# A change to a kernel

A Trainium2 kernel in raw Bass. Each change is traced through the code before it is run; then its result is given, and at the end why.

## The inputs

From the reference program:

~~~python
D_MODEL = 1024
BATCH = 1
SEQ = 256
DEPTH = 2
CHUNK = 64
Q_BLOCK = 128
N_MEM = 256
H_A = 4
DQK_A = 64
DV_A = 2 * DQK_A
H_B = 4
DH_B = 64
LEFT_CHUNKS = 8
REL_MAX = 128
H_C = 4
DH_C = 64
H_IDX = 8
D_IDX = 64
TOPK_MAX = 256
D_MIX = H_A * DV_A + H_B * DH_B + H_C * DH_C
SPLITS = (H_A * 2 * DQK_A, H_A * 2 * DQK_A, H_A * DV_A,
          H_B * DH_B, H_B * DH_B, H_B * DH_B,
          H_C * DH_C, H_C * DH_C, H_C * DH_C,
          H_IDX * D_IDX, D_IDX, H_IDX)
N_IN = sum(SPLITS)
H_X = 4
DH_X = D_MODEL // H_X
D_FF = 2816
N_EXPERTS = 8
TOP_K = 2
D_FF_E = 3584
ALPHA = (2.0 * DEPTH) ** 0.25
BETA = (8.0 * DEPTH) ** -0.25
LN_EPS = 1e-5
RMS_EPS = 1e-6
NEG_INF = -1e30
kernel_name = "hybrid_chunk_causal_diff_band_dsa_moe_encoder"
_drawn_inputs = setup_inputs
def setup_inputs(seed: int = 0) -> dict:
    key = jax.random.key(seed)
    ks = jax.random.split(key, 27)
    def nrm(k, shape, scale):
        return jax.random.normal(k, shape, jnp.float32) * scale
    n_dense = (DEPTH + 1) // 2
    n_moe = DEPTH // 2
    return {
        'x': nrm(ks[0], (BATCH, SEQ, D_MODEL), 1.0),
        'mem': nrm(ks[1], (BATCH, N_MEM, D_MODEL), 1.0),
        'w_in': nrm(ks[2], (DEPTH, D_MODEL, N_IN), D_MODEL ** -0.5),
        'lam_q1': nrm(ks[3], (DEPTH, DQK_A), 0.1),
        'lam_k1': nrm(ks[4], (DEPTH, DQK_A), 0.1),
        'lam_q2': nrm(ks[5], (DEPTH, DQK_A), 0.1),
        'lam_k2': nrm(ks[6], (DEPTH, DQK_A), 0.1),
        'diff_norm_g': 1.0 + nrm(ks[7], (DEPTH, DV_A), 0.02),
        'rel_bias': nrm(ks[8], (DEPTH, H_B, 2 * REL_MAX + 1), 0.1),
        'w_out': nrm(ks[9], (DEPTH, D_MIX, D_MODEL), D_MIX ** -0.5 * BETA),
        'ln1_g': 1.0 + nrm(ks[10], (DEPTH, D_MODEL), 0.02),
        'ln1_b': nrm(ks[11], (DEPTH, D_MODEL), 0.02),
        'xattn_wq': nrm(ks[12], (DEPTH, D_MODEL, D_MODEL), D_MODEL ** -0.5),
        'xattn_wk': nrm(ks[13], (DEPTH, D_MODEL, D_MODEL), D_MODEL ** -0.5),
        'xattn_wv': nrm(ks[14], (DEPTH, D_MODEL, D_MODEL), D_MODEL ** -0.5),
        'xattn_wo': nrm(ks[15], (DEPTH, D_MODEL, D_MODEL), D_MODEL ** -0.5 * BETA),
        'ln2_g': 1.0 + nrm(ks[16], (DEPTH, D_MODEL), 0.02),
        'ln2_b': nrm(ks[17], (DEPTH, D_MODEL), 0.02),
        'ffn_w1': nrm(ks[18], (n_dense, D_MODEL, D_FF), D_MODEL ** -0.5),
        'ffn_w3': nrm(ks[19], (n_dense, D_MODEL, D_FF), D_MODEL ** -0.5),
        'ffn_w2': nrm(ks[20], (n_dense, D_FF, D_MODEL), D_FF ** -0.5 * BETA),
        'moe_router': nrm(ks[21], (n_moe, D_MODEL, N_EXPERTS), D_MODEL ** -0.5),
        'moe_w1': nrm(ks[22], (n_moe, N_EXPERTS, D_MODEL, D_FF_E), D_MODEL ** -0.5),
        'moe_w3': nrm(ks[23], (n_moe, N_EXPERTS, D_MODEL, D_FF_E), D_MODEL ** -0.5),
        'moe_w2': nrm(ks[24], (n_moe, N_EXPERTS, D_FF_E, D_MODEL), D_FF_E ** -0.5 * BETA),
        'ln3_g': 1.0 + nrm(ks[25], (DEPTH, D_MODEL), 0.02),
        'ln3_b': nrm(ks[26], (DEPTH, D_MODEL), 0.02),
    }
def setup_inputs(seed=0):
    import zlib
    import numpy as np
    out = dict(_drawn_inputs(seed))
    spreads = {}
    factors = {'diff_norm_g': 5.533, 'rel_bias': 7.602}
    for name, (base, spread) in spreads.items():
        noise = np.random.default_rng([zlib.crc32(name.encode()), seed]).standard_normal(out[name].shape)
        drawn = base * np.exp(spread * noise) if base else spread * noise
        out[name] = __import__('jax').numpy.asarray(drawn.astype(out[name].dtype))
    for name, factor in factors.items():
        out[name] = (out[name] * factor).astype(out[name].dtype)
    return out
~~~

## The kernel

This version passes the check below. Parts that the changes do not touch are left out, as marked.

~~~python
import math
from contextlib import ExitStack
import numpy as np
import concourse.bass as bass
from concourse import mybir
P = 128
F32 = mybir.dt.float32
F32R = mybir.dt.float32r
BF16 = mybir.dt.bfloat16
I32 = mybir.dt.int32
ALU = mybir.AluOpType
ACT = mybir.ActivationFunctionType
# ... lines 13 to 22 left out
LN_EPS, RMS_EPS = 1e-5, 1e-6
# ... lines 24 to 28 left out
class Signal:
    def __init__(self, sem, per_layer, step=1):
        self.sem, self.per_layer, self.step = sem, per_layer, step
    def wait(self, eng, layer, count):
        eng.wait_ge(self.sem, layer * (self.per_layer * self.step) + count * self.step)
def after(eng, sem, count):
    eng.wait_ge(sem, count + 1)
class Order:
    def __init__(self, eng, sem):
        self.eng, self.sem, self.base, self.n = eng, sem, 0, 0
    def link(self, ins):
        self.n += 1
        ins.then_inc(self.sem, 1)
        self.eng.wait_ge(self.sem, self.base + self.n)
PLAN = [
    ("tile", "HT0", "a"), ("tile", "HT1", "v"), ("tile", "HT2", "a"), ("tile", "HT3", "v"),
    ("tile", "KI", "v"), ("tile", "QI0", "a"), ("tile", "QI1", "a"),
# ... lines 46 to 55 left out
    ("scores", "B1"), ("scores", "C1"), ("max", "B1"), ("max", "C1"), ("exp", "B1"), ("exp", "C1"),
    ("tile", "VA1", "a"), ("tile", "OA0", "v"), ("tile", "OA1", "v"),
    ("tile", "KX0", "a"), ("tile", "TB0", "a"), ("tile", "TC0", "v"),
# ... lines 59 to 66 stand in the diff
    ("tile", "VX0", "a"), ("over", 0), ("tile", "VX1", "a"), ("over", 1),
# ... lines 68 to 74 stand in the diff
TILES = [(x[1], x[2]) for x in PLAN if x[0] == "tile"]
TILE_AT = {name: i for i, (name, _) in enumerate(TILES)}
LAST = {name: "v" if who == "s" else who for name, who in TILES}
TAKEN = {w: [n for n, _ in TILES if LAST[n] == w] for w in "av"}
PARTED = [n for n, who in TILES if who == "s" or n[:2] in ("HT", "HX", "HF")]
GROUPS = [x[1] for x in PLAN if x[0] == "scores"]
PIECES = [x[1] if x[0] == "tile" else f"{x[1]}{x[2]}" for x in PLAN
          if x[0] == "acc" or x[0] == "tile" and x[1][0] in "QKV"]
PIECE_AT = {name: i for i, name in enumerate(PIECES)}
PIECE = 2048
SLOTS = 3
def through(group):
    return GROUPS.index("C0" if group == "B0" else group) + 1
def hybrid_encoder(nc, x, mem, w_in, lam_q1, lam_k1, lam_q2, lam_k2, diff_norm_g, rel_bias, w_out,
                   ln1_g, ln1_b, xattn_wq, xattn_wk, xattn_wv, xattn_wo, ln2_g, ln2_b,
                   ffn_w1, ffn_w3, ffn_w2, moe_router, moe_w1, moe_w3, moe_w2, ln3_g, ln3_b, out):
    _, SEQ, D = x.shape
    N_MEM = mem.shape[1]
    DEPTH = w_in.shape[0]
    N_IN = w_in.shape[2]
    D_FF = ffn_w1.shape[2]
    N_EXPERTS, D_FF_E = moe_w1.shape[1], moe_w1.shape[3]
    KT = D // P
    TB = SEQ // P
    ALPHA = (2.0 * DEPTH) ** 0.25
    assert (SEQ, N_MEM, D, TB, KT, DEPTH) == (256, 256, 1024, 2, 8, 2)
    HALF = D // 2
# ... lines 102 to 116 left out
    PAIRS = D_FF // (2 * P)
    assert PAIRS % 2 == 1 and PAIRS * 2 * P == D_FF
    FIRST = [0, len(PIECES) + 3 * PAIRS]
    ALL = FIRST[1] + len(PIECES)
    EXTRA = (2 * SEQ - 1) // (P + 1)
    assert EXTRA == 3 and TB == 2
    with ExitStack() as ctx:
        def sb(name, shape, dt=F32):
            return ctx.enter_context(nc.sbuf_tensor(name, shape, dt))
        def sem(name):
            return ctx.enter_context(nc.semaphore(name))
# ... lines 128 to 130 left out
        for name, n in (("RAW", SLOTS * PIECE), ("SPH", SLOTS * PIECE), ("SPL", SLOTS * PIECE),
                        ("QK", M_ALL * SEQ), ("VN", TB * D), ("KX", KT * N_MEM), ("VX", TB * D),
                        ("XTH", KT * SEQ), ("XTL", KT * SEQ), ("YMH", KT * N_MEM), ("YML", KT * N_MEM),
                        ("E", 3072), ("PT", 3072), ("H", TB * D)):
# ... lines 135 to 144 left out
        H = over("H", [P, TB, D])
# ... lines 146 to 171 left out
        st = sb("st", [P, TB, 2, 6])
        mv = sb("mv", [P, TB, 2])
        var = sb("var", [P, TB])
# ... lines 175 to 179 left out
        sums = sb("sums", [P, 8, 8])
# ... lines 181 to 235 left out
        S2H = {"a": over("S2ah", [P, PIECE], F32R, "H")[:], "b": over("S2bh", [P, PIECE], F32R, "E", PIECE)[:]}
# ... lines 237 to 258 left out
        before = sb("before", [P, P])
# ... lines 260 to 311 left out
        turned_lo = Signal(sem("turned_lo"), 12)
# ... lines 313 to 321 left out
        sum_done = Signal(sem("sum_done"), 12)
        var_ready = Signal(sem("var_ready"), 8)
        rstd_ready = Signal(sem("rstd_ready"), 8)
        norm_done = Signal(sem("norm_done"), 6)
        resid_done = Signal(sem("resid_done"), 3)
        ffn_g = sem("ffn_g")
        ffn_silu = sem("ffn_silu")
        ffn_u = sem("ffn_u")
        ffn_hidden = sem("ffn_hidden")
# ... lines 331 to 336 stand in the diff
        hi1, hi3 = by_place("hi1"), by_place("hi3")
        lo1, lo3 = by_place("lo1"), by_place("lo3")
# ... lines 339 to 372 left out
        def used(eng, g):
            layer = g >= FIRST[1]
            i = g - FIRST[layer]
            if i >= len(PIECES):
                p, part = (i - len(PIECES) + 1) // 3, (i - len(PIECES) + 1) % 3
                if i == FIRST[1] - 1:
                    eng.wait_ge(ffn_down, PAIRS)
                elif i == len(PIECES):
                    eng.wait_ge(ffn_g, 1)
                elif i == len(PIECES) + 1:
                    eng.wait_ge(ffn_u, 1)
                elif part == 0:
                    eng.wait_ge(ffn_g, p + 1)
                elif part == 1:
                    eng.wait_ge(ffn_down, p)
# ... lines 388 to 396 left out
        def is_small(g):
            return g in FIRST
# ... lines 399 to 405 left out
        def _(sp):
            for b in range(TB):
                sp.dma_start(N[:, b, :], x[0, b * P:(b + 1) * P, :]).then_inc(s_x, 16)
            def load(slot, dst, src):
                sp.dma_start(dst, src).then_inc(raw_loaded[slot], 16)
            def layer_pieces(layer):
                where = {"QI": (w_in, C_QI), "QA": (w_in, C_QA), "KA": (w_in, C_KA), "QB": (w_in, C_QB),
                         "KB": (w_in, C_KB), "VB": (w_in, C_VB), "QC": (w_in, C_QC), "KC": (w_in, C_KC),
                         "VC": (w_in, C_VC), "VA": (w_in, C_VA), "KX": (xattn_wk, 0), "VX": (xattn_wv, 0),
                         "WO": (w_out, 0), "QX": (xattn_wq, 0), "WX": (xattn_wo, 0)}
                for i, name in enumerate(PIECES):
                    g = FIRST[layer] + i
                    if g >= SLOTS:
                        sp.wait_ge(lo_done, g - SLOTS + 1)
                    if name == "KI":
# ... lines 421 to 425 left out
            def feed_forward():
                def piece(slot, w, k, held):
                    sp.wait_ge(lo_done, held)
                    dst = RAW[:, slot * PIECE:(slot + 1) * PIECE]
                    if w is ffn_w2:
                        load(slot, by_rows(dst), w[0][k, :].rearrange("(f p) n -> p f n", p=P))
                    else:
                        load(slot, by_tiles(dst), w[0][:, k].rearrange("(t p) n -> p t n", p=P))
                g = len(PIECES)
                piece(g % SLOTS, ffn_w1, slice(0, 2 * P), g - 2)
                piece((g + 1) % SLOTS, ffn_w3, slice(0, 2 * P), g - 1)
                with sp.Fori(1, PAIRS) as p:
                    now, one_before = bass.ds(p * (2 * P), 2 * P), bass.ds((p - 1) * (2 * P), 2 * P)
                    piece((g + 2) % SLOTS, ffn_w1, now, p * 3 + (g - 3))
                    piece((g + 3) % SLOTS, ffn_w2, one_before, p * 3 + (g - 2))
                    piece((g + 4) % SLOTS, ffn_w3, now, p * 3 + (g - 1))
                g = FIRST[1] - 1
                piece(g % SLOTS, ffn_w2, slice(D_FF - 2 * P, D_FF), g - 2)
# ... lines 444 to 446 left out
            def expert_weights(e, n):
                def up(c, j):
                    col = bass.ds(j * (2 * FE) + (0 if c == "a" else FE), FE)
                    after(sp, lo1[c], n * STEPS + j)
                    sp.dma_start(by_tiles(flat["R1" + c][:]), moe_w1[0, e][:, col].rearrange("(t p) n -> p t n", p=P)
                                 ).then_inc(loaded1[c], 16)
                    after(sp, lo3[c], n * STEPS + j)
                    sp.dma_start(by_tiles(flat["R3" + c][:]), moe_w3[0, e][:, col].rearrange("(t p) n -> p t n", p=P)
                                 ).then_inc(loaded3[c], 16)
# ... lines 456 to 460 left out
                up("a", 0)
                with sp.Fori(0, STEPS - 1) as j:
                    up("b", j)
                    down("a", j)
                    up("a", j + 1)
                    down("b", j)
                up("b", STEPS - 1)
# ... lines 468 to 471 left out
            sp.wait_ge(lo_done, ALL)
# ... lines 473 to 477 left out
            for b in range(TB):
                sp.dma_start(out[0, b * P:(b + 1) * P, :], H[:, b, :]).then_inc(s_out, 16)
            sp.wait_ge(s_out, 16 * TB)
        @block.gpsimd
        def _(pool):
# ... lines 483 to 489 left out
            for i, (gg, bb) in enumerate([(ln3_g, ln3_b), (ln1_g, ln1_b), (ln2_g, ln2_b)]):
                r = i * 2 * KT
                first, layers = (KT, 1) if i == 0 else (0, DEPTH)
                for rows, src in ((rows_g, gg), (rows_b, bb)):
                    pool.dma_start(rows[r + first:r + 2 * KT, :],
# ... lines 495 to 535 left out
            def to_rstd(n, layer, v, out_, width):
                var_ready.wait(pool, layer, n)
                g.tensor_tensor(out_, v, mhalf[:, 0:width], ALU.pow).then_inc(rstd_ready.sem, 1)
            for layer in range(DEPTH):
# ... lines 540 to 544 left out
                for i, (gg, bb) in enumerate(lns):
# ... lines 546 to 551 left out
                    for b in range(TB):
                        to_rstd(3 + 2 * i + b, layer, var[:, b:b + 1], rstd[:, b:b + 1], 1)
        @block.tensor
        def _(pe):
# ... lines 556 to 587 left out
            def parts(g):
                pe.wait_ge(lo_done, g + 1)
                return cut(SPH, g), cut(SPL, g)
# ... lines 591 to 605 stand in the diff
                    r = slice(b * P, (b + 1) * P)
                    for t in range(KT):
                        last = mm3(bank[:, SEQ + b * 8:SEQ + b * 8 + 8], XTH[:, t, r], XTL[:, t, r],
                                   WH[:, t, P:P + 8], WL[:, t, P:P + 8], t == 0, t == KT - 1)
                ready(last)
            def project_turned(name, g, XH, XL, layer):
                bank = begin(name, layer)
                WH, WL = [by_tiles(w) for w in parts(g)]
# ... lines 614 to 619 stand in the diff
            def rows_product(dsts, g, XH, XL):
                WH, WL = [by_tiles(w) for w in parts(g)]
# ... lines 622 to 631 left out
            def accumulate(name, layer):
# ... lines 633 to 642 left out
                for last in rows_product(dsts, FIRST[layer] + PIECE_AT[name], XTH, XTL):
                    last.then_inc(acc_ready.sem, 1)
            def group_free(group, layer):
# ... lines 646 to 655 left out
                else:
                    sum_done.wait(pe, layer, 4)
            def made(ins):
                ins.then_inc(scores_ready.sem, 1)
            def index_dots(b, layer):
                if b == 1:
                    for name in ("KI", "QI0", "QI1"):
                        taken(name, layer)
                    sum_done.wait(pe, layer, 0)
# ... lines 665 to 716 left out
            def scores_x(b, layer):
                if b == 0:
                    for name in ("QX2", "QX3", "KX3"):
# ... lines 720 to 777 left out
                    last = turn(bank[:, m * P:(m + 1) * P], N[:, b, (off + m) * P:(off + m + 1) * P])
                ready(last)
# ... lines 780 to 790 stand in the diff
                elif kind == "KX":
                    project_turned(name, g, YMH, YML, layer)
# ... lines 793 to 811 left out
            def body(layer):
                pe.wait_ge(ffn_hidden, layer * PAIRS)
                for step in PLAN:
                    kind, name = step[0], step[1]
# ... lines 816 to 818 left out
                        index_dots(name, layer)
                    elif kind == "scores":
# ... lines 821 to 837 stand in the diff
                def down(slot, split, made_, first=False, final=False):
                    pe.wait_ge(lo_done, split)
# ... lines 840 to 855 stand in the diff
                down((g + 3) % SLOTS, g + 4, 1, first=True)
                pe.wait_ge(ffn_hidden, 1)
                up((g + 4) % SLOTS, g + 5, 5, ffn_u)
                with pe.Fori(2, PAIRS) as p:
                    pe.wait_ge(ffn_silu, p)
                    up((g + 2) % SLOTS, p * 3 + g, 4, ffn_g)
                    down((g + 3) % SLOTS, p * 3 + (g + 1), p)
                    pe.wait_ge(ffn_hidden, p)
                    up((g + 4) % SLOTS, p * 3 + (g + 2), 5, ffn_u)
                g = FIRST[1] - 1
                down(g % SLOTS, g + 1, PAIRS, final=True)
            def mixture():
                pe.wait_ge(router_lo, 1)
# ... lines 869 to 874 stand in the diff
                pe.wait_ge(chosen_done, 1)
                mm(PS[:, 5, 0:8], before[:], chosen[:, 0, :], start=True, stop=True)
# ... lines 877 to 901 left out
                def up(c, which, k):
                    after(pe, (lo1 if which == 0 else lo3)[c], k + 1)
                    if which == 0:
                        after(pe, silu_done[c], k)
                    else:
                        after(pe, hidden_done[c], k)
                    WH, WL = (S1H, S1L) if which == 0 else (S3H, S3L)
                    WH, WL = by_tiles(WH[c]), by_tiles(WL[c])
                    bank = 2 + 2 * which + (c == "b")
                    for t in range(KT):
                        last = mm3(PS[:, bank, 0:FE], XGH[:, t, :], XGL[:, t, :], WH[:, t, :], WL[:, t, :],
                                   t == 0, t == KT - 1)
                    last.then_inc((g_ready if which == 0 else u_ready)[c], 1)
# ... lines 915 to 920 left out
                def down(c, k, first=False, final=False):
# ... lines 922 to 924 left out
                    for f in range(2):
                        r = slice(f * P, (f + 1) * P)
                        for half in range(2):
                            q = slice(half * HALF, (half + 1) * HALF)
                            last = mm3(PS[:, half, :], HTH[c][:, r], HTL[c][:, r], WH[:, f, q], WL[:, f, q],
                                       first and f == 0, final and f == 1)
                    last.then_inc(w2_used[c], 1)
                def start(n):
                    pe.wait_ge(gather_hi, n + 1)
                    pe.wait_ge(gather_lo, n + 1)
                    up("a", 0, n * STEPS)
                def item(n, ahead):
                    k0 = n * STEPS
                    up("a", 1, k0)
                    up("b", 0, k0)
# ... lines 940 to 945 left out
                    up("b", 1, k0)
                    pe.wait_ge(gatedT_done, n + 1)
                    down("a", k0, first=True)
                    with pe.Fori(1, STEPS) as j:
                        k = k0 + j
                        up("a", 0, k)
                        turn_hidden("b", k - 1)
                        up("a", 1, k)
                        down("b", k - 1)
                        up("b", 0, k)
                        turn_hidden("a", k)
                        up("b", 1, k)
# ... lines 958 to 964 left out
                    down("b", k, final=True)
# ... lines 966 to 969 left out
                    for i, bank in enumerate((7, 0, 1, 6)):
                        half, b = i // 2, i % 2
                        mm(PS[:, bank, :], GATEDT[:, b * P:(b + 1) * P],
                           YE[:, half * HALF:(half + 1) * HALF], start=True, stop=True
# ... lines 974 to 976 left out
                for c in "ab":
                    for signal in (g_ready, u_ready, turned_ready):
                        pe.sem_inc(signal[c], 1)
# ... lines 980 to 1025 left out
        NORM_ROW = {"HT": 0, "HX": 2, "HF": 4}
# ... lines 1027 to 1043 left out
        def _(act):
# ... lines 1045 to 1047 left out
            def split(g):
                act.wait_ge(raw_loaded[g % SLOTS], 16 * (g // SLOTS + 1))
                if g >= SLOTS:
                    used(act, g - SLOTS)
                if is_small(g):
                    for dst, src in zip(small_places(SPH, g), small_raw(g)):
                        last = high(dst, src)
                else:
                    last = high(cut(SPH, g), cut(RAW, g))
                last.then_inc(hi_done, 1)
            act.wait_ge(mem_ready, 1)
            for i in range(KT // 2):
                last = high(YMH[:, 2 * i:2 * i + 2, :].rearrange("p m t -> p (m t)"), PS[:, 1 + i, :])
# ... lines 1061 to 1067 stand in the diff
            act.wait_ge(columns_done, 3)
            act.wait_ge(dist_done, 1)
            act.wait_ge(s_table_out, 16)
# ... lines 1071 to 1105 left out
            def exps(group, layer):
                i = GROUPS.index(group)
                max_done.wait(act, layer, max(through(group), i + 1))
                for m in range(maps_of(group)):
                    last = a.activation(EV[group][:, m, :], score(group, m), ACT.Exp, bias=nmx[:, i, m:m + 1],
                                        scale=SCALE_X if group[0] == "X" else SCALE,
                                        accum_out=sums[:, i, m:m + 1])
                last.then_inc(exp_done.sem, 1)
# ... lines 1114 to 1122 stand in the diff
                        elif step[2] == "a":
                            take(name, layer)
                        elif step[2] == "s":
                            take_high(name, layer)
                    elif kind == "dots":
                        dots_ready.wait(act, layer, 2 - name)
# ... lines 1129 to 1140 stand in the diff
                    act.wait_ge(held, uses)
                    r = slice(slot * PIECE, (slot + 1) * PIECE)
                    high(SPH[:, r], RAW[:, r]).then_inc(hi_done, 1)
                def silu(p):
                    act.wait_ge(ffn_g, p + 1)
                    act.wait_ge(ffn_hidden, p)
                    a.activation(FSIL, PS[:, 4, :], ACT.Silu).then_inc(ffn_silu, 1)
                def split_hidden(p):
                    act.wait_ge(ffn_hidden, p + 1)
# ... lines 1150 to 1155 stand in the diff
                split(g + 4)
                assert (g + 2) // SLOTS == (g + 3) // SLOTS == (g + 4) // SLOTS - 1
                first = 16 * ((g + 2) // SLOTS + 1)
                with act.Fori(1, PAIRS - 1) as p:
                    silu(p)
                    split_ring((g + 2) % SLOTS, p * 16 + first, ffn_g, p + 1)
                    split_ring((g + 3) % SLOTS, p * 16 + first, ffn_down, p)
                    split_hidden(p)
                    split_ring((g + 4) % SLOTS, p * 16 + (first + 16), ffn_u, p + 1)
                silu(PAIRS - 1)
                split(FIRST[1] - 1)
# ... lines 1167 to 1173 stand in the diff
                resid_done.wait(act, 1, 2)
                for b in range(TB):
                    last = high(HRH[:, b, :], H[:, b, :])
# ... lines 1177 to 1204 left out
                def item(n, ahead):
                    k0 = n * STEPS
                    def step(c, k, last_turned, following, gates=False):
# ... lines 1208 to 1216 left out
                    step("a", k0, None, ("b", k0))
                    step("b", k0, ("a", k0), ("a", k0 + 1), gates=True)
                    with act.Fori(1, STEPS - 1) as j:
                        step("a", k0 + j, ("b", k0 + j - 1), ("b", k0 + j))
                        step("b", k0 + j, ("a", k0 + j), ("a", k0 + j + 1))
                    k = k0 + (STEPS - 1)
                    step("a", k, ("b", k - 1), ("b", k))
# ... lines 1224 to 1233 left out
                    a.activation(YE[:, 0:HALF], PS[:, 0, :], ACT.Copy).then_inc(y_act, 1)
# ... lines 1235 to 1253 left out
        def _(dve):
# ... lines 1255 to 1261 left out
            v.tensor_scalar(tail[:, P:2 * P], maskI[t8, 0:P], PT[t8, 2 * P + R - 1:2 * P + R], None,
                            ALU.add).then_inc(tail_done, 1)
# ... lines 1264 to 1276 left out
            for i in range(2):
                o.link(v.tensor_tensor(sq[:, i, :].rearrange("p (l d) -> p l d", l=DEPTH), lq[:, 2 * i],
                                       lq[:, 2 * i + 1], ALU.mult))
                last = v.tensor_reduce(lsum[:, i, :], sq[:, i, :].rearrange("p (l d) -> p l d", l=DEPTH),
                                       AX, ALU.add)
            last.then_inc(lam_ready, 1)
            dve.wait_ge(lam_exp, 1)
            for l in range(DEPTH):
                o.link(v.tensor_tensor(neglam[:, l:l + 1], lexp[:, 1, l:l + 1], lexp[:, 0, l:l + 1], ALU.subtract))
                o.link(v.tensor_scalar(neglam[:, l:l + 1], neglam[:, l:l + 1], -lam_inits[l], None, ALU.add))
            def low(dst, src, hi):
                return v.tensor_tensor(dst, src, hi, ALU.subtract)
            def split(g):
                dve.wait_ge(hi_done, g + 1)
                if is_small(g):
                    for dst, src, hi in zip(small_places(SPL, g), small_raw(g), small_places(SPH, g)):
                        last = low(dst, src, hi)
                else:
                    last = low(cut(SPL, g), cut(RAW, g), cut(SPH, g))
                last.then_inc(lo_done, 1)
            dve.wait_ge(mem_hi, 1)
            for i in range(KT // 2):
                m = slice(2 * i, 2 * i + 2)
# ... lines 1300 to 1306 stand in the diff
            dve.wait_ge(s_x, 16 * TB)
            for b in range(TB):
                o.link(v.tensor_copy(H[:, b, :], N[:, b, :]))
            setup_links = o.n
            def turned(kind, layer):
                def affine(k):
                    name = f"{kind}{k}"
                    tile_ready.wait(dve, layer, TILE_AT[name] + 1)
                    for t in range(2):
                        last = v.tensor_scalar(TURN[k][:, t * SEQ:(t + 1) * SEQ],
                                               tile_bank(name)[:, t * SEQ:(t + 1) * SEQ],
                                               column(LG, NORM_ROW[kind], layer, 2 * k + t),
                                               column(LB, NORM_ROW[kind], layer, 2 * k + t), ALU.mult, ALU.add)
                    last.then_inc(tile_taken["v"].sem, 1)
                def split_rows(k):
# ... lines 1322 to 1324 left out
                    low(lo, TURN[k], hi).then_inc(turned_lo.sem, 1)
# ... lines 1326 to 1331 left out
            def take(name, layer):
                tile_ready.wait(dve, layer, TILE_AT[name] + 1)
                bank = tile_bank(name)
                if name == "KI":
# ... lines 1336 to 1351 left out
            def select(b, part, layer):
                n = NKEYS[b]
                score, rest = isc[:, 0:n], work[:, 0:n]
                if part == 0:
                    relu_done.wait(dve, layer, 2 - b)
                    tile_taken["v"].wait(dve, layer, TAKEN["v"].index("KI") + 1)
                    selected.wait(dve, layer, b)
                    for h in range(H_IDX):
                        o.link(v.scalar_tensor_tensor(out=score, in0=DOT[b][:, place(h, H_IDX), :],
                                                      scalar=WI[:, b, h:h + 1],
                                                      in1=maskI[:, 2 * P - n:] if h == 0 else score,
                                                      op0=ALU.mult, op1=ALU.add))
# ... lines 1364 to 1382 left out
            def inverse_sums(group, layer):
# ... lines 1384 to 1386 left out
                o.link(v.reciprocal(rs[:, i, 0:n], sums[:, i, 0:n]))
                return i
            def mix_maps(b, layer):
# ... lines 1390 to 1392 left out
                o.link(v.scalar_tensor_tensor(out=mix[:], in0=pair(sums, 0), scalar=neglam[:, bass.ds(layer, 1)],
                                              in1=pair(rs, 1), op0=ALU.mult, op1=ALU.mult))
                for h in range(H_A):
                    e0, e1 = EV[group][:, h, :], EV[group][:, H_A + h, :]
                    last = v.scalar_tensor_tensor(out=e0, in0=e1, scalar=mix[:, h:h + 1], in1=e0,
                                                  op0=ALU.mult, op1=ALU.add)
                last.then_inc(probs_ready.sem, 1)
            def rows_a(b, layer):
# ... lines 1401 to 1409 left out
                o.link(v.tensor_reduce(ss[:], sq, AX, ALU.add))
                v.tensor_scalar(ss[:], ss[:], 1.0 / DV_A, RMS_EPS, ALU.mult, ALU.add).then_inc(var_ready.sem, 1)
# ... lines 1412 to 1414 left out
            def rows_bc(b, layer):
# ... lines 1416 to 1419 left out
                for g, c in (("B", 0), ("C", 256)):
# ... lines 1421 to 1424 left out
                                           ALU.mult)
                    if g == "B":
# ... lines 1427 to 1437 stand in the diff
                                ).then_inc(norm_done.sem, 1)
            def residual_sum(half, b, first, layer):
                z = H[:, b, half * HALF:(half + 1) * HALF]
                v.scalar_tensor_tensor(out=z, in0=z, scalar=ALPHA, in1=PS[:, 2 * half + b, :], op0=ALU.mult,
                                       op1=ALU.add).then_inc(sum_done.sem, 1)
            def residual_rows(o, which, layer):
                norm_done.wait(dve, layer, 2 * which + 2)
                gb_loaded.wait(dve, layer, which + 1)
                for b in range(TB):
                    o.link(v.tensor_tensor(H[:, b, :], N[:, b, :], GB[:, 0, :], ALU.mult))
# ... lines 1448 to 1462 stand in the diff
                group = f"X{b}"
                i = inverse_sums(group, layer)
                r = rs[:, i, 0:4].rearrange("p (h u) -> p h u", u=1).to_broadcast([P, 4, N_MEM])
                v.tensor_tensor(EV[group], EV[group], r, ALU.mult).then_inc(probs_ready.sem, 1)
# ... lines 1467 to 1475 stand in the diff
                        elif name[:2] == "OA":
                            rows_a(int(name[2]), layer)
# ... lines 1478 to 1480 left out
                        elif step[2] == "v":
                            take(name, layer)
                        elif step[2] == "s":
                            take_low(name, layer)
                    elif kind == "select":
                        select(name, step[2], layer)
                    elif kind == "max":
                        maxima(name, layer)
                    elif kind == "mix":
# ... lines 1490 to 1507 stand in the diff
                    dve.wait_ge(hi_done, made_)
                    r = slice(slot * PIECE, (slot + 1) * PIECE)
                    low(SPL[:, r], RAW[:, r], SPH[:, r]).then_inc(lo_done, 1)
                def hidden(p):
# ... lines 1512 to 1514 left out
                    v.tensor_tensor(FHID, FSIL, PS[:, 5, :], ALU.mult).then_inc(ffn_hidden, 1)
                    dve.wait_ge(ffn_hi, p + 1)
# ... lines 1517 to 1522 stand in the diff
                with dve.Fori(1, PAIRS - 1) as p:
                    split_ring((g + 2) % SLOTS, p * 3 + (g + 3))
                    split_ring((g + 3) % SLOTS, p * 3 + (g + 4))
                    hidden(p)
                    split_ring((g + 4) % SLOTS, p * 3 + (g + 5))
                split(FIRST[1] - 1)
# ... lines 1529 to 1544 stand in the diff
                EIGHT = slice(0, N_EXPERTS)
                o.link(v.memset(logit[:], FILL))
                o.link(v.memset(take1[:], FILL))
# ... lines 1548 to 1563 left out
                o.link(v.tensor_scalar(gw[:, :, 2:3], gw[:, :, 1:2], 1.0, None, ALU.add))
                o.link(v.reciprocal(gw[:, :, 2:3], gw[:, :, 2:3]))
                o.link(v.tensor_tensor(gw[:, :, 3:4], gw[:, :, 1:2], gw[:, :, 2:3], ALU.mult))
                for b in range(TB):
                    o.link(v.tensor_tensor(gate[:, b, :], chosen[:, b, :], gtmp[:, b, :], ALU.subtract))
                    o.link(v.tensor_scalar(gtmp[:, b, :], gtmp[:, b, :], gw[:, b, 2:3], None, ALU.mult))
                    o.link(v.scalar_tensor_tensor(out=gate[:, b, :], in0=gate[:, b, :], scalar=gw[:, b, 3:4],
                                                  in1=gtmp[:, b, :], op0=ALU.mult, op1=ALU.add))
# ... lines 1572 to 1574 left out
                o.link(v.tensor_reduce(full[:, 3:4], ctmp[:], AX, ALU.add))
                o.link(v.tensor_scalar(ctmp[:], ctmp[:], -64.0, 64.0, ALU.mult, ALU.add))
                o.link(v.tensor_tensor(cand[:], ctmp[:], iota_s[0:1, EIGHT], ALU.add))
                for j in range(EXTRA):
                    o.link(v.tensor_reduce(full[:, j:j + 1], cand[:], AX, ALU.min))
                    o.link(v.tensor_scalar(ctmp[:], cand[:], full[:, j:j + 1], 64.0, ALU.is_equal, ALU.mult))
                    o.link(v.tensor_tensor(cand[:], cand[:], ctmp[:], ALU.add))
                o.link(v.tensor_scalar(full[:, 0:EXTRA], full[:, 0:EXTRA], float(N_EXPERTS - 1), None, ALU.min))
                v.tensor_copy(fulli[:], full[:]).then_inc(table_done, 1)
                norm_done.wait(dve, DEPTH - 1, 4)
                for b in range(TB):
                    o.link(v.tensor_scalar(N[:, b, :], H[:, b, :], ALPHA, None, ALU.mult))
                dve.wait_ge(rows_hi, 1)
                for b in range(TB):
                    last = low(HRL[:, b, :], H[:, b, :], HRH[:, b, :])
                last.then_inc(rows_lo, 1)
                for c in "ab":
                    for signal in (lo1, lo3, hidden_done, turned_done):
                        dve.sem_inc(signal[c], 1)
# ... lines 1594 to 1626 left out
                def item(e, n, ahead):
                    def step(c, k, last_turned, following):
# ... lines 1629 to 1635 left out
                    step("a", k0, None, ("b", k0))
                    step("b", k0, ("a", k0), ("a", k0 + 1))
                    if ahead:
                        onehots(e + 1, n + 1, 0)
                    with dve.Fori(1, STEPS - 1) as j:
                        step("a", k0 + j, ("b", k0 + j - 1), ("b", k0 + j))
                        step("b", k0 + j, ("a", k0 + j), ("a", k0 + j + 1))
                    k = k0 + (STEPS - 1)
                    step("a", k, ("b", k - 1), ("b", k))
# ... lines 1645 to 1653 left out
                    v.tensor_copy(YE[:, HALF:D], PS[:, 1, :]).then_inc(y_dve, 1)
# ... lines 1655 to 1657 left out
                    for i, bank in enumerate((7, 0, 1, 6)):
                        half, b = i // 2, i % 2
                        z = N[:, b, half * HALF:(half + 1) * HALF]
                        dve.wait_ge(scatter_ready, n * 4 + (i + 1))
                        v.tensor_tensor(z, z, PS[:, bank, :], ALU.add).then_inc(scatter_done, 1)
# ... lines 1663 to 1678 left out
                for b in range(TB):
                    statistics(o, N, b, layer)
# ... lines 1681 to 1710 left out
~~~

## The check

Each version is built for the chip and then run in the instruction-level simulator with its race detector on. The run must end, and the outputs must be finite and agree with the reference within bounds. A version can fail by a data race, a semaphore race, a deadlock, NaN or inf, wrong values, a read of memory that it has not written, or a refusal by the build. The simulator fills memory that was never written with NaN and refuses most reads of bytes that still belong to an earlier tile.

## Change 1, to the kernel above

~~~diff
--- before.py
+++ after.py
@@ -59,8 +59,8 @@
     ("tile", "KX1", "a"), ("tile", "TB1", "a"), ("tile", "TB2", "v"), ("tile", "TC1", "a"), ("tile", "TC2", "v"),
     ("tile", "OBC0", "v"), ("tile", "OBC1", "v"),
     ("tile", "YA0", "s"), ("tile", "YB0", "s"), ("tile", "YA1", "s"), ("tile", "YB1", "s"),
-    ("acc", "WO", 0), ("acc", "WO", 1), ("acc", "WO", 2), ("acc", "WO", 3), ("sums", 0),
-    ("tile", "KX2", "a"), ("tile", "KX3", "a"), ("norm", 0),
+    ("acc", "WO", 0), ("acc", "WO", 1), ("acc", "WO", 2), ("acc", "WO", 3), ("norm", 0),
+    ("tile", "KX2", "a"), ("tile", "KX3", "a"),
     ("tile", "HX0", "a"), ("tile", "HX1", "v"), ("tile", "HX2", "a"), ("tile", "HX3", "v"),
     ("tile", "QX0", "a"), ("tile", "QX1", "a"), ("residual", 0), ("tile", "QX2", "a"), ("tile", "QX3", "a"),
     ("scores", "X0"), ("scores", "X1"), ("max", "X0"), ("max", "X1"), ("exp", "X0"), ("exp", "X1"),
@@ -68,7 +68,7 @@
     ("tile", "TX0", "a"), ("tile", "TX1", "v"), ("tile", "VX2", "a"), ("tile", "TX2", "a"), ("tile", "TX3", "v"),
     ("tile", "VX3", "a"),
     ("tile", "OX0", "s"), ("tile", "OX1", "s"), ("tile", "OX2", "s"), ("tile", "OX3", "s"),
-    ("acc", "WX", 0), ("acc", "WX", 1), ("acc", "WX", 2), ("acc", "WX", 3), ("sums", 1), ("norm", 1),
+    ("acc", "WX", 0), ("acc", "WX", 1), ("acc", "WX", 2), ("acc", "WX", 3), ("norm", 1),
     ("tile", "HF0", "a"), ("tile", "HF1", "v"), ("tile", "HF2", "a"), ("tile", "HF3", "v"),
     ("residual", 1),
 ]
@@ -331,6 +331,7 @@
         ffn_hi = sem("ffn_hi")
         ffn_lo = sem("ffn_lo")
         ffn_down = sem("ffn_down")
+        ffn_first_rows = sem("ffn_first_rows")
         def by_place(name):
             return {c: sem(f"{name}_{c}") for c in "ab"}
         loaded1, loaded3, loaded2 = by_place("loaded1"), by_place("loaded3"), by_place("loaded2")
@@ -591,15 +592,21 @@
             def turned_rows(name, layer):
                 bank = begin(name, layer)
                 k = int(name[2])
-                for t in (2 * k, 2 * k + 1):
-                    for b in range(TB):
+                for b in range(TB):
+                    if k == 0 and (layer or name != "HT0"):
+                        norm_done.wait(pe, layer, {"HT": -TB, "HX": 0, "HF": TB}[name[:2]] + b + 1)
+                    for t in (2 * k, 2 * k + 1):
                         c = (t % 2) * SEQ + b * P
                         last = turn(bank[:, c:c + P], N[:, b, t * P:(t + 1) * P])
                 ready(last)
+            def fresh(count, t, layer):
+                if t % 2 == 0:
+                    turned_lo.wait(pe, layer, count + t // 2 + 1)
             def project_small(g, layer):
                 bank = begin("KI", layer)
                 WH, WL = [w[:, 0:KT * (P + 8)].rearrange("p (t n) -> p t n", t=KT) for w in parts(g)]
                 for t in range(KT):
+                    fresh(0, t, layer)
                     mm3(bank[:, 0:SEQ], WH[:, t, 0:P], WL[:, t, 0:P], XTH[:, t, :], XTL[:, t, :],
                         t == 0, t == KT - 1)
                 for b in range(TB):
@@ -614,6 +621,8 @@
                 for m in range(2):
                     c = slice(m * P, (m + 1) * P)
                     for t in range(KT):
+                        if name == "QX0" and m == 0:
+                            fresh(4, t, layer)
                         last = mm3(bank[:, m * SEQ:(m + 1) * SEQ], WH[:, t, c], WL[:, t, c], XH[:, t, :], XL[:, t, :],
                                    t == 0, t == KT - 1)
                 ready(last)
@@ -780,11 +789,7 @@
             def tile(name, layer):
                 kind, i = name[:2], int(name[-1]) if name[-1].isdigit() else 0
                 g = FIRST[layer] + PIECE_AT[name] if name in PIECE_AT else None
-                if name in ("KI", "QX0"):
-                    turned_lo.wait(pe, layer, 4 if name == "KI" else 8)
                 if kind in ("HT", "HX", "HF"):
-                    if i == 0:
-                        norm_done.wait(pe, layer, {"HT": 0, "HX": 2, "HF": 4}[kind])
                     turned_rows(name, layer)
                 elif name == "KI":
                     project_small(g, layer)
@@ -821,17 +826,18 @@
                         {"A": scores_a, "B": scores_b, "C": scores_c, "X": scores_x}[name[0]](int(name[1]), layer)
                     elif kind == "acc":
                         accumulate(f"{name}{step[2]}", layer)
-                turned_lo.wait(pe, layer, 12)
                 sum_done.wait(pe, layer, 8)
             def feed_forward():
                 FIRST_FFN = len(PIECES)
-                def up(slot, split, bank, signal):
+                def up(slot, split, bank, signal, first=False):
                     pe.wait_ge(lo_done, split)
                     r = slice(slot * PIECE, (slot + 1) * PIECE)
                     WH, WL = by_tiles(SPH[:, r]), by_tiles(SPL[:, r])
                     for m in range(2):
                         c = slice(m * P, (m + 1) * P)
                         for t in range(KT):
+                            if first and m == 0:
+                                fresh(8, t, 0)
                             last = mm3(PS[:, bank, m * SEQ:(m + 1) * SEQ], WH[:, t, c], WL[:, t, c],
                                        XTH[:, t, :], XTL[:, t, :], t == 0, t == KT - 1)
                     last.then_inc(signal, 1)
@@ -840,16 +846,18 @@
                     pe.wait_ge(ffn_lo, made_)
                     r = slice(slot * PIECE, (slot + 1) * PIECE)
                     WH, WL = by_rows(SPH[:, r]), by_rows(SPL[:, r])
-                    for f in range(2):
-                        for b in range(TB):
+                    for b in range(TB):
+                        for f in range(2):
                             for half in range(2):
                                 c = slice(half * HALF, (half + 1) * HALF)
                                 q = slice(b * P, (b + 1) * P)
                                 last = mm3(PS[:, 2 * half + b, :], FHH[:, f, q], FHL[:, f, q], WH[:, f, c],
                                            WL[:, f, c], first and f == 0, final and f == 1)
+                        if final and b == 0:
+                            last.then_inc(ffn_first_rows, 1)
                     last.then_inc(ffn_down, 1)
                 g = FIRST_FFN
-                up(g % SLOTS, g + 1, 4, ffn_g)
+                up(g % SLOTS, g + 1, 4, ffn_g, first=True)
                 up((g + 1) % SLOTS, g + 2, 5, ffn_u)
                 pe.wait_ge(ffn_silu, 1)
                 up((g + 2) % SLOTS, g + 3, 4, ffn_g)
@@ -869,6 +877,8 @@
                 for b in range(TB):
                     r = slice(b * P, (b + 1) * P)
                     for t in range(KT):
+                        if b == 0:
+                            fresh(8, t, 1)
                         last = mm3(PS[:, 4, b * 8:b * 8 + 8], XTH[:, t, r], XTL[:, t, r],
                                    routerh[:, t, :], routerl[:, t, :], t == 0, t == KT - 1)
                 last.then_inc(router_ready, 1)
@@ -1061,7 +1071,7 @@
             last.then_inc(mem_hi, 1)
             act.wait_ge(lam_ready, 1)
             a.activation(lam_work[:, 2 * DEPTH:4 * DEPTH], lam_work[:, 0:2 * DEPTH], ACT.Exp).then_inc(lam_exp, 1)
-            for g in range(SLOTS):
+            for g in range(SLOTS - 1):
                 split(g)
             act.wait_ge(s_router, 16)
             high(routerh[:], router[:]).then_inc(router_hi, 1)
@@ -1114,9 +1124,12 @@
             def body(layer):
                 for step in PLAN:
                     kind, name = step[0], step[1]
-                    piece = None
+                    piece = f"{name}{step[2]}" if kind == "acc" else name
+                    if piece in PIECE_AT:
+                        g = FIRST[layer] + PIECE_AT[piece] + SLOTS - 1
+                        if g < ALL:
+                            split(g)
                     if kind == "tile":
-                        piece = name
                         if name[:2] in NORM_ROW:
                             if name[2] == "0":
                                 turned(name[:2], layer)
@@ -1129,12 +1142,6 @@
                         a.activation(DOT[name], DOTS[name], ACT.Relu).then_inc(relu_done.sem, 1)
                     elif kind == "exp":
                         exps(name, layer)
-                    elif kind == "acc":
-                        piece = f"{name}{step[2]}"
-                    if piece in PIECE_AT:
-                        g = FIRST[layer] + PIECE_AT[piece] + SLOTS
-                        if g < ALL:
-                            split(g)
             def feed_forward():
                 def split_ring(slot, loads, held, uses):
                     act.wait_ge(raw_loaded[slot], loads)
@@ -1150,6 +1157,7 @@
                     act.wait_ge(ffn_down, p)
                     high(FHH[:].rearrange("p f t -> p (f t)"), FHID).then_inc(ffn_hi, 1)
                 g = len(PIECES)
+                split(g + 2)
                 silu(0)
                 split(g + 3)
                 split_hidden(0)
@@ -1167,7 +1175,6 @@
                 split(FIRST[1])
                 split_hidden(PAIRS - 1)
                 split(FIRST[1] + 1)
-                split(FIRST[1] + 2)
             def mixture():
                 act.wait_ge(logit_done, 1)
                 a.activation(gw[:, :, 1:2], gw[:, :, 0:1], ACT.Exp).then_inc(exp2_done, 1)
@@ -1300,7 +1307,7 @@
                 last = low(YML[:, m, :].rearrange("p m t -> p (m t)"), PS[:, 1 + i, :],
                            YMH[:, m, :].rearrange("p m t -> p (m t)"))
             last.then_inc(mem_done, 1)
-            for g in range(SLOTS):
+            for g in range(SLOTS - 1):
                 split(g)
             dve.wait_ge(router_hi, 1)
             low(routerl[:], router[:], routerh[:]).then_inc(router_lo, 1)
@@ -1427,11 +1434,15 @@
                         o.link(last)
                 last.then_inc(tile_taken["v"].sem, 1)
                 tile_taken["v"].wait(dve, layer, TAKEN["v"].index(name) + 1)
+            def half_statistics(o, z, b, half):
+                o.link(v.bn_stats(st[:, b, half, :], z[:, b, half * HALF:(half + 1) * HALF]))
+            def variance(o, b):
+                o.link(v.bn_aggr(mv[:, b, :], st[:, b].rearrange("p c s -> p (c s)")))
+                v.tensor_scalar(var[:, b:b + 1], mv[:, b, 1:2], LN_EPS, None, ALU.add).then_inc(var_ready.sem, 1)
             def statistics(o, z, b, layer):
                 for half in range(2):
-                    o.link(v.bn_stats(st[:, b, half, :], z[:, b, half * HALF:(half + 1) * HALF]))
-                o.link(v.bn_aggr(mv[:, b, :], st[:, b].rearrange("p c s -> p (c s)")))
-                v.tensor_scalar(var[:, b:b + 1], mv[:, b, 1:2], LN_EPS, None, ALU.add).then_inc(var_ready.sem, 1)
+                    half_statistics(o, z, b, half)
+                variance(o, b)
             def normalise(z, b, which, layer):
                 rstd_ready.wait(dve, layer, 3 + 2 * which + b)
                 v.tensor_scalar(N[:, b, :], z[:, b, :], mv[:, b, 0:1], rstd[:, b:b + 1], ALU.subtract, ALU.mult
@@ -1448,15 +1459,15 @@
                 o.link(v.tensor_tensor(H[:, 0, :], H[:, 0, :], GB[:, 1, :], ALU.add))
                 v.tensor_tensor(H[:, 1, :], H[:, 1, :], GB[:, 1, :], ALU.add).then_inc(resid_done.sem, 1)
                 resid_done.wait(dve, layer, which + 1)
-            def sublayer_sums(which, layer):
+            def sublayer_norm(which, layer):
                 for half in range(2):
                     for b in range(TB):
                         acc_ready.wait(dve, layer, 8 * which + 4 * half + 2 + b + 1)
                         residual_sum(half, b, 4 * which, layer)
-            def sublayer_norm(which, layer):
-                sum_done.wait(dve, layer, 4 * which + 4)
-                for b in range(TB):
-                    statistics(o, H, b, layer)
+                        sum_done.wait(dve, layer, 4 * which + 2 * half + b + 1)
+                        half_statistics(o, H, b, half)
+                        if half == 1:
+                            variance(o, b)
                 for b in range(TB):
                     normalise(H, b, which, layer)
             def normalise_probs(b, layer):
@@ -1467,9 +1478,12 @@
             def body(layer):
                 for step in PLAN:
                     kind, name = step[0], step[1]
-                    piece = None
+                    piece = f"{name}{step[2]}" if kind == "acc" else name
+                    if piece in PIECE_AT:
+                        g = FIRST[layer] + PIECE_AT[piece] + SLOTS - 1
+                        if g < ALL:
+                            split(g)
                     if kind == "tile":
-                        piece = name
                         if name[:2] in NORM_ROW:
                             if name[2] == "0":
                                 turned(name[:2], layer)
@@ -1490,18 +1504,10 @@
                         mix_maps(name, layer)
                     elif kind == "over":
                         normalise_probs(name, layer)
-                    elif kind == "sums":
-                        sublayer_sums(name, layer)
                     elif kind == "norm":
                         sublayer_norm(name, layer)
                     elif kind == "residual":
                         residual_rows(o, name, layer)
-                    elif kind == "acc":
-                        piece = f"{name}{step[2]}"
-                    if piece in PIECE_AT:
-                        g = FIRST[layer] + PIECE_AT[piece] + SLOTS
-                        if g < ALL:
-                            split(g)
             def feed_forward(layer):
                 o = Order(dve, order_ffn)
                 def split_ring(slot, made_):
@@ -1517,6 +1523,7 @@
                     low(FHL[:].rearrange("p f t -> p (f t)"), FHID, FHH[:].rearrange("p f t -> p (f t)")
                         ).then_inc(ffn_lo, 1)
                 g = len(PIECES)
+                split(g + 2)
                 split(g + 3)
                 hidden(0)
                 split(g + 4)
@@ -1529,16 +1536,18 @@
                 split(FIRST[1])
                 hidden(PAIRS - 1)
                 split(FIRST[1] + 1)
-                dve.wait_ge(ffn_down, PAIRS)
-                for half in range(2):
-                    for b in range(TB):
+                for b in range(TB):
+                    if b == 0:
+                        dve.wait_ge(ffn_first_rows, 1)
+                    else:
+                        dve.wait_ge(ffn_down, PAIRS)
+                    for half in range(2):
                         residual_sum(half, b, 8, layer)
-                sum_done.wait(dve, layer, 12)
-                for b in range(TB):
-                    statistics(o, H, b, layer)
+                        sum_done.wait(dve, layer, 8 + 2 * b + half + 1)
+                        half_statistics(o, H, b, half)
+                    variance(o, b)
                 for b in range(TB):
                     normalise(H, b, 2, layer)
-                split(FIRST[1] + 2)
                 residual_rows(o, 2, layer)
             def mixture(layer):
                 o = Order(dve, order_moe)
~~~

### Trace

1. The diff, in order.
- PLAN: ("sums", i) goes; ("norm", 0) moves before KX2 and KX3.
- New semaphore `ffn_first_rows`.
- `turned_rows`: b becomes the outer loop, with a `norm_done` wait per row block.
- `fresh`: `turned_lo` waits per pair of t, in KI, QX0, the first FFN `up` (bank 4) and the router (bank 4). The whole waits 4, 8 and 12 go.
- `down`: b outer, f inner; the last call signals after b=0.
- ACT and DVE: weight splits run before piece i with offset SLOTS-1, not after it with SLOTS. The start does two splits; `split(g + 2)` enters feed_forward and `split(FIRST[1] + 2)` leaves it.
- DVE: bn_stats per half, interleaved with the sums (banks 0 to 3, H, st, mv, var).

2. Split sequence. The old order was 0,1,2 and then i+3 after piece i. The new order is 0,1 and then i+2 before piece i: KI gives 2, QI0 gives 3. With L = len(PIECES), layer 0 ends at split L+1. feed_forward then does g+2 = L+2, g+3, g+4, the loop, FIRST[1]-1, FIRST[1], FIRST[1]+1. Layer 1's KI does FIRST[1]+2. No index is skipped or repeated, on ACT or on DVE, so the `hi_done` and `lo_done` counts keep their meaning. `if g < ALL` drops the last two.

3. Can the later split starve PE? PE at piece i needs `lo_done` i+1, and split i was issued before piece i-2. Split i+2 needs `used` of i-1, which PE finishes before piece i. Steps between pieces i-1 and i ask PE for no weight piece beyond i-1. For FIRST[1]+2, `used` on FIRST[1]-1 is `wait_ge(ffn_down, PAIRS)`, already reached. SP's `lo_done` thresholds lag the same way: piece 3 needs one low split. No cycle appears.

4. FFN entry. ACT does split(g+2), then silu(0); DVE does split(g+2), split(g+3), hidden(0). PE's two first `up` calls need `lo_done` g+1 and g+2, both from the body. The slot of g+2 last held piece g-1, and ACT checks `used` before writing SPH. DVE writes SPL only after `hi_done`.

5. Name lookup in `body`: `piece = ... else name` may be an int for norm, over or select, or "B1" for scores. Neither kind is in PIECE_AT, whose tile names start with Q, K or V and whose acc names are WO0 and so on. No stray split results.

6. `sublayer_norm` counts. Sums run (half 0,b0), (0,b1), (1,b0), (1,b1); `4*which + 2*half + b + 1` gives 1,2,3,4, then 5 to 8. Each wait follows its own increment, so bn_stats reads a finished half of H. Half 1 calls `variance(o, b)` after both stats of that b, and the links order st before bn_aggr and mv before its readers. `var_ready` still rises b0 then b1, counts 3 and 4 for norm 0, as the pool's `3 + 2 * i + b` wants. The number of links is unchanged: four stats and two aggregates.

7. Does norm 0 before KX2 block anything? It needs WO0 to WO3 on PE, whose splits precede it, and the pool's pow. KX3's split was issued at WO3. PE runs KX2 and KX3 from YMH meanwhile. HX0 then waits for the norm. Nothing loops back.

8. `turned_rows` counts. HX: 1 then 2. HF: 3 then 4. HT in layer 1: 6-2+1 = 5 then 6. HT0 in layer 0 is skipped, where the old count was zero. N[:, 0] is written by the first `normalise` and N[:, 1] by the second on the same DVE queue; the Trainium skill states that VectorE's queue is strict FIFO. k>0 follows HX0 on PE, so both waits are behind it. Transposes fill disjoint columns and accumulate nothing.

9. `fresh` counts. KI: 1 to 4; QX0: 5 to 8; the first `up`: 9 to 12; router: 12+9 to 12+12. Only even t waits, and t=2k, 2k+1 are both covered by turn k. m=1, and the router's b=1, come after all four. `low` reads `hi`, so `turned_lo` covers XTH too. The order of the `split_rows` calls is left out; that they run k = 0 to 3 is an assumption.

10. Removed wait 12: besides XTH, it also ensured the HF banks were read. The first `up` now writes bank 4 after only count 9. Could HF1, HF2 or HF3 still sit in bank 4? The skill makes PE-write against a read of one bank an error. `tile_bank` is left out. If tiles rotate over banks 4 to 7, the index matters. Printed tiles after the omitted part: VA1, OA0, OA1 (3), KX0, TB0, TC0 (3), five, two OBC, four Y, two KX, four HX, four QX, VX0 and VX1, then TX0, TX1, VX2, TX2, TX3, VX3 (6), four OX, four HF: 43. Printed before: 7. The omitted part plausibly holds QA0, QA1, KA0, KA1, QB, KB, QC, KC, VB, VC, VA0 and three TA: 14. The total is 64, so HF0 has index 60, divisible by 4, and on that rotation would land on bank 4. Count 9 proves that HF0 was turned, split high and split low, hence read from PSUM. Bank 5 is first written after all four counts. The router's bank 4 gets the same cover in layer 1, and bank 5 again comes later. On that reading the wait is sufficient; the bank map itself is unseen.

11. KI and QX0 banks: `begin` now runs before the turned waits. Its lines are left out, but it guards these two tiles' banks too, and the new order asks it for nothing special.

12. `down`. For each b: f=0 over halves 0 and 1, then f=1. Start is `first and f == 0` on bank 2*half+b, one group per bank, so a bank clear touches no other group. In the last call the matmul for b=0, f=1, half=1 signals `ffn_first_rows`. The skill has matmuls complete in program order, so banks 0 and 2 are final. DVE reads 0 and 2 while PE writes 1 and 3: different banks. For b=1 DVE waits for `ffn_down` at PAIRS. The two increments sit on different matmuls.

13. FFN sums: `8 + 2 * b + half + 1` gives 9,10,11,12 in issue order; variance b0 then b1 gives `var_ready` 7 and 8. PE's later layer-1 wait for 12 still means all four.

14. TURN or FSIL aliases: silu(0) waits for `ffn_g` 1, which comes after all of `turned_lo` 12, so the early start exposes no buffer to ACT's FFN writes.

15. Weighing. No count is off and no wait cycle was found. The riskiest new access is the first `up` (and the router) writing bank 4 while HF1 to HF3 are still being read; `fresh(8, t, 0)` at t=0 closes it if HF0 owns bank 4, as the supposed rotation and the reconstructed tile count would give. A bank conflict there is the fault to expect if that reconstruction is wrong. The forecast is that the version passes.

Verdict before the run: it passes the check (chance of passing: 82 in 100).

### Result

The version passed the check.

## Why change 1 passed

A near version deadlocked:

~~~text
DeadlockException: Deadlock detected!
simulate(): machine quiescent with 55 timeline(s) still parked — deadlock:
  core 0 I-149: parked on SemWait { wait: SyncWait { sync_type: semaphore, id: 127, ant_name: Some("lo_done"), wait_mode: sem_ge_imm, wait_value: Some(26), wait_reg: None }, receive_overhead_ns: 0 }
  core 0 I-2293: parked on SemWait { wait: SyncWait { sync_type: semaphore, id: 148, ant_name: Some("norm_done"), wait_mode: sem_ge_imm, wait_value: Some(3), wait_reg: None }, receive_overhead_ns: 29 }
~~~

From that version to this one:

~~~diff
--- before.py
+++ after.py
@@ -594,6 +594,6 @@
                 k = int(name[2])
                 for b in range(TB):
-                    if k == 0:
-                        norm_done.wait(pe, layer, {"HT": 0, "HX": 2, "HF": 4}[name[:2]] + (b + 1 if name[:2] != "HT" else 0))
+                    if k == 0 and (layer or name != "HT0"):
+                        norm_done.wait(pe, layer, {"HT": -TB, "HX": 0, "HF": TB}[name[:2]] + b + 1)
                     for t in (2 * k, 2 * k + 1):
                         c = (t % 2) * SEQ + b * P
~~~

The easiest place to break is the new per-row-block wait in `turned_rows`. `norm_done` has 6 increments a layer. `normalise` adds one per row block, so norm 0 brings layer 0 to 2, norm 1 to 4 and the last norm to 6. The removed line waited for `{"HT": 0, "HX": 2, "HF": 4}[kind]`, the count after both blocks. One block at a time therefore needs that total less TB, plus b + 1. `{"HT": -TB, "HX": 0, "HF": TB}[name[:2]] + b + 1` gives 1, 2 for HX, 3, 4 for HF, and 5, 6 for HT in layer 1. `(layer or name != "HT0")` skips layer 0's HT0, which has no earlier norm.

The near version added b + 1 to the old totals of HX and HF and left HT's alone: HX0 in layer 0 waits for 2 + 1 = 3. Only norm 1 makes the third increment, and norm 1 needs the WX products that PE issues after HX0. So PE waits on its own later work. The message shows this: `norm_done` parked at `wait_value: Some(3)`. The wait on `lo_done` 26 is likely SP's load queue, stalled behind it.

The rule comes from the code: a wait may ask only for increments whose producers do not depend on the waiter's own later instructions.

On a chip. No chip run of this version is shown, and a pass in the simulator leaves that open.

The trace in hindsight. The forecast was right. Step 8 decided it: "HX: 1 then 2. HF: 3 then 4", and 6 - 2 + 1 = 5 then 6 for HT in layer 1, which is where the near version differs. Step 6 supports it with the order of the two norms' row blocks. 

Step 10 rested on a guess at omitted tiles and an unseen bank map, and step 9 on the assumed order of `split_rows`; step 11 rested on the unprinted `begin`. The pass settles these doubts for the simulator's run only. The trace's riskiest access was the PSUM bank of step 10, while the fault that really occurred nearby lay in the count of step 8, which it also closed.

To carry over. When one wait for a whole stage is split into a wait per row block, and the producer adds one per row block in block order, recompute each threshold as the count before the stage plus the block number, counted from 1. Check that the increment asked for does not depend on the waiting engine's own later instructions.
